# A change to a kernel

A Trainium2 kernel in Tile. Each change is traced through the code before it is run; then its result is given, and at the end why.

## The inputs

From the reference program:

~~~python
D_MODEL = 2048
BATCH = 1
SEQ = 256
DEPTH = 1
D_FF = 5632
FFN_RES_SCALE = 0.5
FOURIER_WIDTH = D_MODEL // 2
FOURIER_GROUPS = 4
FOURIER_GROUP_DIM = FOURIER_WIDTH // FOURIER_GROUPS
LRU_WIDTH = D_MODEL // 2
LRU_HEADS = 8
LRU_HEAD_DIM = LRU_WIDTH // LRU_HEADS
LRU_C = 8.0
N_DIRECTIONS = 2
CONV_WIDTH = 4
CONV_PAD_LEFT = 2
CONV_PAD_RIGHT = CONV_WIDTH - 1 - CONV_PAD_LEFT
N_BRANCHES = 2
IN_WIDTH = FOURIER_WIDTH + 2 * LRU_WIDTH + N_BRANCHES * D_MODEL
RMS_EPS = 1e-6
kernel_name = 'hybrid_fnet_rglru_macaron_encoder'
_drawn_inputs = setup_inputs
def setup_inputs(seed: int = 0) -> dict:
    key = jax.random.key(seed)
    ks = jax.random.split(key, 24)
    L, D, F = DEPTH, D_MODEL, D_FF
    H, Hd = LRU_HEADS, LRU_HEAD_DIM
    def nrm(k, shape, fan_in):
        return jax.random.normal(k, shape, jnp.float32) * (fan_in ** -0.5)
    def gain(k, shape):
        return 1.0 + 0.01 * jax.random.normal(k, shape, jnp.float32)
    def bias(k, shape):
        return 0.01 * jax.random.normal(k, shape, jnp.float32)
    a_c = jax.random.uniform(ks[14], (L, N_DIRECTIONS, H, Hd), jnp.float32, 0.9, 0.999)
    s_lam = a_c ** (1.0 / LRU_C)
    lru_lambda = jnp.log(s_lam) - jnp.log1p(-s_lam)
    return {
        'x': jax.random.normal(ks[0], (BATCH, SEQ, D), jnp.float32),
        'ffn1_norm': gain(ks[1], (L, D)),
        'ffn1_w_gate': nrm(ks[2], (L, D, F), D),
        'ffn1_w_up': nrm(ks[3], (L, D, F), D),
        'ffn1_w_down': nrm(ks[4], (L, F, D), F),
        'mix_norm': gain(ks[5], (L, D)),
        'w_in': nrm(ks[6], (L, D, IN_WIDTH), D),
        'b_gates': bias(ks[7], (L, N_BRANCHES, D)),
        'conv_w': nrm(ks[8], (L, CONV_WIDTH, LRU_WIDTH), CONV_WIDTH),
        'conv_b': bias(ks[9], (L, LRU_WIDTH)),
        'lru_wa': nrm(ks[10], (L, N_DIRECTIONS, H, Hd, Hd), Hd),
        'lru_ba': bias(ks[11], (L, N_DIRECTIONS, H, Hd)),
        'lru_wx': nrm(ks[12], (L, N_DIRECTIONS, H, Hd, Hd), Hd),
        'lru_bx': bias(ks[13], (L, N_DIRECTIONS, H, Hd)),
        'lru_lambda': lru_lambda,
        'proj_a': nrm(ks[15], (L, FOURIER_WIDTH, D), FOURIER_WIDTH),
        'proj_b': nrm(ks[16], (L, LRU_WIDTH, D), LRU_WIDTH),
        'w_out': nrm(ks[17], (L, D, D), D),
        'ffn2_norm': gain(ks[18], (L, D)),
        'ffn2_w_gate': nrm(ks[19], (L, D, F), D),
        'ffn2_w_up': nrm(ks[20], (L, D, F), D),
        'ffn2_w_down': nrm(ks[21], (L, F, D), F),
        'final_norm': gain(ks[22], (D,)),
    }
def setup_inputs(seed=0):
    import zlib
    import numpy as np
    out = dict(_drawn_inputs(seed))
    spreads = {}
    factors = {'ffn1_norm': 8.0,
     'mix_norm': 23.437,
     'b_gates': 46.238,
     'lru_ba': 64.0,
     'lru_bx': 53.038,
     'ffn2_norm': 63.893,
     'final_norm': 32.016,
     'conv_b': 8.0}
    for name, (base, spread) in spreads.items():
        noise = np.random.default_rng([zlib.crc32(name.encode()), seed]).standard_normal(out[name].shape)
        drawn = base * np.exp(spread * noise) if base else spread * noise
        out[name] = __import__('jax').numpy.asarray(drawn.astype(out[name].dtype))
    for name, factor in factors.items():
        out[name] = (out[name] * factor).astype(out[name].dtype)
    return out
~~~

## The kernel

This version passes the check below.

~~~python
from contextlib import ExitStack
import concourse.bass as bass
import concourse.tile as tile
from concourse import mybir
from concourse._compat import with_exitstack
F32 = mybir.dt.float32
F32R = mybir.dt.float32r
AF = mybir.ActivationFunctionType
ALU = mybir.AluOpType
P = 128
T = 256
D = 2048
F = 5632
KD = D // P
KF = F // P
NH = 8
EPS = 1e-6
CH = 16
PC = 8
WARM = 10
X_AFTER = {1: 4, 2: 8, 4: 12}
HT = 130
NB = F // 512
SPLIT = [0] + [3, 4] * 5
GROUPS_DN = [(2, 4)] + [(1, KF)] * (KD // 2 - 2)
def pair_order(s):
    rest, seven = list(range(s, 8)), list(range(s))
    out = [rest.pop(0)]
    while rest or seven:
        if len(rest) > len(seven) + 1 or not seven:
            out.append(rest.pop(0))
        else:
            out.append(seven.pop(0))
            if rest:
                out.append(rest.pop(0))
    return out
C_G1, C_GM, C_G2, C_GF = 0, 16, 32, 48
C_BG = 64
C_CW = 96
C_CB = 128
C_BA = 136
C_BX = 152
C_LAM = 168
NPAR = 184
@with_exitstack
def encoder_kernel(ctx: ExitStack, tc, xT, par, tab, gu1, dn1, win, gates_w, proj, wout, gu2, dn2, eye, outT):
    nc = tc.nc
    ACT, DVE, PE, SP = nc.scalar, nc.vector, nc.tensor, nc.sync
    no_sync = mybir.DependencyInfo(mybir.DependencyClass.NoSync, mybir.DependencyReason.DATA)
    def traced():
        return nc.cur_bb.bb.instructions
    def keep_order(start):
        last = {}
        for i in traced()[start:]:
            if i.engine in last:
                tc.add_manual_dep(i, last[i.engine].name, no_sync, reason="the program's order")
            last[i.engine] = i
    const = ctx.enter_context(tc.tile_pool(name="const", bufs=1))
    wraw = ctx.enter_context(tc.tile_pool(name="wraw", bufs=3))
    unit = ctx.enter_context(tc.tile_pool(name="unit", bufs=35))
    wspl = ctx.enter_context(tc.tile_pool(name="wspl", bufs=8))
    work = ctx.enter_context(tc.tile_pool(name="work", bufs=2))
    psum = ctx.enter_context(tc.tile_pool(name="psum", bufs=4, space=bass.MemoryType.PSUM))
    dram = ctx.enter_context(tc.tile_pool(name="dram", bufs=1, space=bass.MemoryType.DRAM))
    pr = const.tile([P, NPAR], F32, name="pr")
    ones = const.tile([P, P], F32, name="ones")
    DVE.memset(ones, 1.0)
    sp8 = const.tile([P, 16], F32, name="sp8")
    nsp8 = const.tile([P, 16], F32, name="nsp8")
    ACT.copy(sp8, ones[:, 0:16])
    ident = const.tile([P, P], F32, name="ident")
    def unit_tile(dt, shape=(P, 2, 512), name="u"):
        return unit.tile(list(shape), dt, tag="u", name=name)
    class Residual:
        def __init__(self):
            self.new()
        def new(self):
            self.tiles = [unit_tile(F32, (P, 4, T), name="x") for _ in range(KD // 4)]
        def __getitem__(self, key):
            p, k, t = key
            if isinstance(k, int):
                return self.tiles[k // 4][p, k % 4, t]
            assert k.start // 4 == (k.stop - 1) // 4
            return self.tiles[k.start // 4][p, k.start % 4:k.start % 4 + k.stop - k.start, t]
        def put(self, to):
            for i, t in enumerate(self.tiles):
                SP.dma_start(to[:, 4 * i:4 * i + 4, :], t)
        def get(self, src):
            self.new()
            for i, t in enumerate(self.tiles):
                SP.dma_start(t, src[:, 4 * i:4 * i + 4, :])
    x = Residual()
    def new_ps():
        return psum.tile([P, 2, 512], F32, tag="ps", name="ps")
    def col(c):
        return pr[:, c:c + 1]
    warm = new_ps()
    for i in range(WARM):
        PE.matmul(warm[:, 0, 0:P], lhsT=ones, rhs=ones, start=True, stop=True)
    streams = [("gu1", gu1), ("dn1", dn1), ("win", win), ("gates", gates_w), ("proj", proj), ("wout", wout),
               ("gu2", gu2), ("dn2", dn2)]
    chunks, items, first_item = [], [], {}
    for nm, ap in streams:
        first_item[nm] = len(items)
        for c in range(ap.shape[0]):
            if nm in ("gu1", "gu2"):
                blk, n = divmod(c, 8)
                seven = pair_order(SPLIT[blk])[n] < SPLIT[blk]
                items.append((len(chunks), "seven" if seven else "eight" if SPLIT[blk] else "plain"))
            else:
                items += [(len(chunks), h) for h in range(CH // PC)]
            chunks.append(ap[c])
    raws, pieces = {}, {}
    st = {"load": 0, "prep": 0}
    def load_upto(c):
        while st["load"] <= min(c, len(chunks) - 1):
            r = wraw.tile([P, CH * P], F32, tag="raw", name="raw")
            if st["load"] == 0:
                SP.dma_start(pr[:, 0:C_BG], par[:, 0:C_BG])
                SP.dma_start(x[:, 0:2, :], xT[:, 0:2, :])
                SP.dma_start(r[:, 0:4 * P], chunks[0][:, 0:4 * P])
                SP.dma_start(x[:, 2:4, :], xT[:, 2:4, :])
                SP.dma_start(r[:, 4 * P:8 * P], chunks[0][:, 4 * P:8 * P])
                SP.dma_start(r[:, 8 * P:16 * P], chunks[0][:, 8 * P:16 * P])
            elif st["load"] <= 4:
                c = st["load"]
                half = CH * P // 2
                SP.dma_start(r[:, 0:half], chunks[c][:, 0:half])
                SP.dma_start(r[:, half:], chunks[c][:, half:])
                if c in X_AFTER:
                    k = X_AFTER[c]
                    SP.dma_start(x[:, k:k + 4, :], xT[:, k:k + 4, :])
                if c == 4:
                    SP.dma_start(pr[:, C_BG:], par[:, C_BG:])
            else:
                SP.dma_start(r, chunks[st["load"]])
            raws[st["load"]] = r
            st["load"] += 1
    def hi_lo(src, cuts=((0, 2),), pool=None):
        hi, lo = ((pool or wspl).tile([P, 2, 512], F32R, tag="u" if pool else "w", name=n) for n in ("whi", "wlo"))
        for a, b in cuts:
            ACT.copy(hi[:, a:b, :], src[:, a:b, :])
            DVE.tensor_tensor(lo[:, a:b, :], src[:, a:b, :], hi[:, a:b, :].bitcast(F32), ALU.subtract)
        return hi, lo
    def prep_eight(r, first, pool=None):
        out = {}
        for i, names in ((0, ("B12", "B11")), (2, ("B21", "B22"))):
            hi, lo = hi_lo(r[:, i:i + 2, :], ((0, 1), (1, 2)) if first and i == 0 else ((0, 2),), pool)
            for k, n in enumerate(names):
                out[n] = (hi[:, k, :], lo[:, k, :])
        return out
    def prep_seven(r, out):
        b13, b22, t24h, t13h = (unit_tile(F32R, name=n) for n in ("bh", "b22", "t24h", "t13h"))
        t13, t24 = unit_tile(F32, name="t13"), unit_tile(F32, name="t24")
        ACT.copy(b13, r[:, 1:3, :])
        ACT.copy(b22[:, 0, :], r[:, 3, :])
        DVE.tensor_tensor(t13, r[:, 0:4:3, :], r[:, 1::-1, :], ALU.subtract)
        DVE.tensor_tensor(t24[:, 0, :], r[:, 3, :], t13[:, 0, :], ALU.subtract)
        DVE.tensor_tensor(t24[:, 1, :], r[:, 2, :], t24[:, 0, :], ALU.subtract)
        out["B22"] = (b22[:, 0, :], b22[:, 1, :])
        def rest():
            ACT.copy(t24h, t24)
            ACT.copy(t13h, t13)
            DVE.tensor_tensor(b22[:, 1, :], r[:, 3, :], b22[:, 0, :].bitcast(F32), ALU.subtract)
            for names, src, hi in ((("B11", "B21"), r[:, 1:3, :], b13), (("T2", "T4"), t24, t24h), (("T1", "T3"), t13, t13h)):
                lo = unit_tile(F32R, name="lo")
                DVE.tensor_tensor(lo, src, hi.bitcast(F32), ALU.subtract)
                for k, n in enumerate(names):
                    out[n] = (hi[:, k, :], lo[:, k, :])
        return rest
    def prep_upto(q, between=None):
        while st["prep"] <= min(q, len(items) - 1):
            i = st["prep"]
            c, kind = items[i]
            load_upto(c + 2)
            r = raws[c].rearrange("p (s w) -> p s w", s=4)
            if kind == "seven":
                pieces[i] = {}
                rest = prep_seven(r, pieces[i])
                if between is not None:
                    between()
                rest()
            elif kind in ("eight", "plain"):
                pieces[i] = prep_eight(r, i == 0, unit if kind == "plain" and c % 2 else None)
            else:
                hi, lo = hi_lo(r[:, 2 * kind:2 * kind + 2, :])
                pieces[i] = tuple(z.rearrange("p a w -> p (a w)") for z in (hi, lo))
            st["prep"] += 1
            if st["prep"] == len(items) or items[st["prep"]][0] != c:
                del raws[c]
    LOOK = 2
    def run_stream(nm, ops, tile0=0, hooks={}):
        base = first_item[nm] + tile0 // PC
        for q0 in range(0, len(ops), PC):
            q = base + q0 // PC
            prep_upto(q + LOOK)
            hooks.get(q0 // PC, lambda: None)()
            hi, lo = pieces.pop(q)
            group = ops[q0:q0 + PC]
            for t, (o, mv, first, last, done, wide) in enumerate(group):
                w = hi[:, t * P:(t + 1) * P]
                if wide:
                    PE.matmul(o[:, 0:512], lhsT=w, rhs=mv(0, 512), start=first, stop=False)
                else:
                    PE.matmul(o[:, 0:256], lhsT=w, rhs=mv(0, 256), start=first, stop=False)
                    PE.matmul(o[:, 0:256], lhsT=w, rhs=mv(256, 512), start=False, stop=False)
            for t, (o, mv, first, last, done, wide) in enumerate(group):
                PE.matmul(o[:, 0:256], lhsT=lo[:, t * P:(t + 1) * P], rhs=mv(0, 256), start=False, stop=last)
            for op in group:
                if op[4] is not None:
                    op[4]()
    class Pair:
        def __init__(self):
            self.ps = None
        def side(self, i):
            def get():
                if self.ps is None:
                    self.ps = new_ps()
                return self.ps[:, i, :]
            return get
    class Lazy:
        def __init__(self, get):
            self.get, self.v = get, None
        def __getitem__(self, k):
            if self.v is None:
                self.v = self.get()
            return self.v[k]
    def pair_ops(jobs, cut=None, wide=True, each=False):
        n = len(jobs[0][0])
        cut = cut or n
        sides = []
        for m0, m1, done in jobs:
            pair = Pair()
            for i, movs in enumerate((m0, m1)):
                if each:
                    pair = Pair()
                    last = lambda done=done, pair=pair, i=i: done(pair.ps, i)
                else:
                    last = (lambda done=done, pair=pair: done(pair.ps)) if i else None
                sides.append((Lazy(pair.side(i)), movs, last))
        ops = []
        for k0 in range(0, n, cut):
            for o, movs, done in sides:
                for k in range(k0, k0 + cut):
                    ops.append((o, movs[k], k == 0, k == n - 1, done if k == n - 1 else None, wide))
        return ops
    def mov(tile_, i):
        return lambda a, b: tile_[:, i, a:b]
    def gather(ps, scale=None, name="t"):
        s = work.tile([P, 2, T], F32, tag="s", name="s")
        ACT.copy(s, ps[:, :, 256:512])
        t = work.tile([P, 2, T], F32, tag="t", name=name, bufs=3)
        DVE.tensor_tensor(t, ps[:, :, 0:256], s, ALU.add)
        return t
    def times_r(out, t, R):
        DVE.tensor_tensor(out, t, R.unsqueeze(1).to_broadcast([P, 2, T]), ALU.mult)
    def split_to(src, hi, lo):
        ACT.copy(hi, src)
        DVE.tensor_tensor(lo, src, hi.bitcast(F32), ALU.subtract)
    def gain_split(j, cg, mt):
        for i in range(2):
            k = 2 * j + i
            ACT.activation(mt[:, i, 0:256], x[:, k, :], AF.Copy, scale=col(cg + k))
            DVE.scalar_tensor_tensor(mt[:, i, 256:512], x[:, k, :], col(cg + k),
                                     mt[:, i, 0:256].bitcast(F32), ALU.mult, ALU.subtract)
    def sq_acc(j, acc):
        sq = acc if j == 0 else work.tile([P, 2, T], F32, tag="sq", name="sq")
        ACT.activation(sq, x[:, 2 * j:2 * j + 2, :], AF.Square)
        if j:
            DVE.tensor_tensor(acc, acc, sq, ALU.add)
    def rms_scale(acc):
        ps = new_ps()
        for i in range(2):
            PE.matmul(ps[:, 0, 0:256], lhsT=ones, rhs=acc[:, i, :], start=i == 0, stop=i == 1)
        ss = work.tile([P, 2, T], F32, tag="s", name="ss")
        ms, sd = ss[:, 0, :], ss[:, 1, :]
        DVE.tensor_scalar(ms, ps[:, 0, 0:256], 1.0 / D, EPS, ALU.mult, ALU.add)
        ACT.activation(sd, ms, AF.Sqrt)
        ye = work.tile([P, 2, T], F32, tag="t", name="ye", bufs=3)
        y, e = ye[:, 0, :], ye[:, 1, :]
        DVE.reciprocal(y, sd)
        DVE.tensor_tensor(e, ms, y, ALU.mult)
        DVE.tensor_tensor(e, e, y, ALU.mult)
        DVE.tensor_scalar(e, e, -0.5, 1.5, ALU.mult, ALU.add)
        R = work.tile([P, T], F32, tag="R", name="R")
        DVE.tensor_tensor(R, y, e, ALU.mult)
        return R
    def new_acc():
        return work.tile([P, 2, T], F32, tag="acc", name="acc")
    BANKS = ("P3", "P2", "P4", "X", "P1", "P6", "P5", "P7")
    EIGHT = [("P3", "A11", "B12"), ("P3", "A12", "B22"), ("P2", "A11", "B11"), ("P2", "A12", "B21"),
             ("P4", "A21", "B11"), ("P4", "A22", "B21"), ("X", "A21", "B12"), ("X", "A22", "B22")]
    SEVEN = [("P3", "S4", "B22"), ("P2", "A12", "B21"), ("P4", "A22", "T4"), ("P1", "A11", "B11"), ("P6", "S2", "T2"),
             ("P5", "S1", "T1"), ("P7", "S3", "T3")]
    def act_part(norm, p, name):
        i = int(name[1:])
        if name[0] == "S":
            t = norm.sm[p]
            return tuple(t[:, z, P * (i - 1):P * i] for z in range(2))
        row, k = i // 10 - 1, i % 10 - 1
        t = norm.m[p]
        return tuple(t[:, k, 256 * z + P * row:256 * z + P * (row + 1)] for z in range(2))
    def gate_up(nm, norm, hooks, gd, cols_at):
        base = first_item[nm]
        pb = [new_ps() for _ in range(4)]
        bank = {n: pb[i // 2][:, i % 2, :] for i, n in enumerate(BANKS)}
        late, ready, EARLY = [], [], 4
        def combine(b, n):
            g = late[0](n)
            if n == 4:
                late.pop(0)
                ready.append((b, g))
        def block(b):
            R = norm.cols
            a, d, g = (unit_tile(F32, name=n) for n in ("ga", "gd", "gb"))
            if SPLIT[b] == 0:
                def evict(n):
                    ACT.copy((a if n in ("P2", "P4") else d)[:, int(n in ("P4", "X")), :], bank[n])
                def rest(step):
                    if step < 2:
                        ACT.activation(a[:, step, :], a[:, step, :], AF.Silu, scale=norm.cols[:, step:step + 1])
                    if step > 2:
                        i = step - 3
                        DVE.scalar_tensor_tensor(g[:, i, :], d[:, i, :], norm.cols[:, i:i + 1], a[:, i, :], ALU.mult, ALU.mult)
                    return g
                return evict, rest
            c = unit_tile(F32, name="gc")
            xt = work.tile([P, 2 * T], F32, tag="s", name="xt")
            to = {"X": xt, "P3": d[:, 1, :], "P2": a[:, 0, :], "P1": g[:, 0, :], "P4": d[:, 0, :], "P6": a[:, 1, :],
                  "P5": c[:, 1, :], "P7": c[:, 0, :]}
            def evict(n):
                ACT.copy(to[n], bank[n])
            def add_to(o, t):
                nc.gpsimd.dma_start(o, t, accum_op=ALU.add)
            def both(t):
                return t.to_broadcast([P, 2, 512])
            def rest(step):
                if step == 0:
                    DVE.tensor_tensor(a, a, both(g[:, 0:1, :]), ALU.add)
                    DVE.tensor_tensor(xt, xt, c[:, 1, :], ALU.add)
                    DVE.tensor_tensor(c, c, both(a[:, 1:2, :]), ALU.add)
                elif step == 1:
                    add_to(d, c)
                    add_to(xt, c[:, 0, :])
                elif step == 2:
                    ACT.activation(a[:, 0, :], a[:, 0, :], AF.Silu, scale=R[:, 0:1])
                elif step == 3:
                    ACT.activation(d[:, 0, :], d[:, 0, :], AF.Silu, scale=R[:, 1:2])
                    DVE.scalar_tensor_tensor(g[:, 0, :], d[:, 1, :], R[:, 0:1], a[:, 0, :], ALU.mult, ALU.mult)
                else:
                    DVE.scalar_tensor_tensor(g[:, 1, :], xt, R[:, 1:2], d[:, 0, :], ALU.mult, ALU.mult)
                return g
            return evict, rest
        def turn(b, g):
            o = pb[3]
            for j in range(4):
                for h in range(2):
                    PE.transpose(o[:, j // 2, 256 * (j % 2) + P * h:256 * (j % 2) + P * (h + 1)],
                                        g[:, h, P * j:P * (j + 1)], ident)
            gt = unit_tile(F32, name="gt")
            ACT.copy(gt, o)
            ACT.dma_start(gd[b], gt)
        for b in range(NB):
            s = SPLIT[b]
            order = pair_order(s)
            todo = []
            for n, p in enumerate(order):
                prods = SEVEN if p < s else EIGHT
                if b == 0 and n == 0:
                    prods = sorted(prods, key=lambda z: z[1] in ("A12", "A22"))
                todo.append([(o, p, x, y) for o, x, y in prods])
            flat = [z[0] for w in todo for z in w]
            left = {o: flat.count(o) for o in set(flat)}
            begun, gone, out = set(), set(), []
            for n, w in enumerate(todo):
                q = base + 8 * b + n
                prep_upto(q + 1)
                hooks.get(8 * b + n, lambda: None)()
                if 8 * b + n == cols_at:
                    norm.columns(pb[2])
                parts = pieces.pop(q)
                for i, (o, p, x, y) in enumerate(w):
                    if b > 1 and n == 1 and i == 3:
                        turn(*ready.pop(0))
                    (xh, xl), (yh, yl) = act_part(norm, p, x), parts[y]
                    left[o] -= 1
                    for k, (lhs, rhs) in enumerate(((xh, yh), (xh, yl), (xl, yh))):
                        PE.matmul(bank[o], lhsT=lhs, rhs=rhs, start=o not in begun, stop=left[o] == 0 and k == 2)
                        begun.add(o)
                full = [o for i in range(0, 8, 2) for o in BANKS[i:i + 2] if o in left and left[o] == 0 and o not in gone
                        and all(left.get(z, 0) == 0 for z in BANKS[i:i + 2])]
                gone.update(full)
                if full and not out:
                    out.extend(block(b))
                    late.append(out[1])
                def empty(k):
                    for o in full[:k]:
                        out[0](o)
                    del full[:k]
                prep_upto(q + LOOK, lambda: empty(EARLY))
                empty(8)
                if b and n < 5:
                    combine(b - 1, n)
        return lambda n: combine(NB - 1, n), lambda: turn(*ready.pop(0))
    def ffn(gu_nm, dn_nm, norm, after, cols_at, hooks={}, last=None, dn_hooks={}):
        start = len(traced())
        gd = [dram.tile([P, 2, 512], F32, name=f"{dn_nm}_{b}") for b in range(NB)]
        G, raw_g = [], []
        def load_g(b):
            if b < NB:
                t = unit_tile(F32, name="gf")
                SP.dma_start(t, gd[b])
                raw_g.append(t)
        def split_g(b):
            if b < NB:
                for i in range(2):
                    G.append(unit_tile(F32R, name="G"))
                    split_to(raw_g[b][:, i, :].rearrange("p (a t) -> p a t", a=2), G[-1][:, :, 0:256], G[-1][:, :, 256:512])
        hooks = dict(hooks) | {8 * NB - 4: lambda: load_g(0), 8 * NB - 3: lambda: load_g(1), 8 * NB - 1: lambda: split_g(0)}
        combine, turn = gate_up(gu_nm, norm, hooks, gd, cols_at)
        def ahead(t):
            def run():
                if t < 5:
                    combine(t)
                if t in (1, 5):
                    turn()
                load_g(t + 2)
                split_g(t + 1)
            return run
        dn_hooks = dict(dn_hooks) | {2 * t: ahead(t) for t in range(NB)}
        movs = [(lambda a, b, k=k: G[k // 2][:, k % 2, a:b]) for k in range(KF)]
        jobs = []
        for j in range(KD // 2):
            def done(ps, j=j):
                residual(ps, j, 0.5)
                after(j)
            jobs.append((movs, movs, done))
        def last_done(ps, i):
            k = KD - 2 + i
            DVE.scalar_tensor_tensor(x[:, k, :], ps[:, i, 0:256], 0.5, x[:, k, :], ALU.mult, ALU.add)
            last(i)
        ops, j = [], 0
        for n, cut in GROUPS_DN:
            if last and j == KD // 2 - 1:
                ops += pair_ops([(movs, movs, last_done)], wide=False, each=True)
            else:
                ops += pair_ops(jobs[j:j + n], cut)
            j += n
        run_stream(dn_nm, ops, 0, dn_hooks)
        keep_order(start)
    def residual(ps, j, scale):
        xs = x[:, 2 * j:2 * j + 2, :]
        s = work.tile([P, 2, T], F32, tag="s", name="s")
        ACT.activation(s, ps[:, :, 256:512], AF.Copy, scale=scale)
        DVE.tensor_tensor(s, s, xs, ALU.add)
        DVE.scalar_tensor_tensor(xs, ps[:, :, 0:256], scale, s, ALU.mult, ALU.add)
    def root_columns(tot, y):
        ms, e = (work.tile([P, 2], F32, tag=n, name=n, bufs=1) for n in ("sm1", "sm3"))
        DVE.tensor_scalar(ms, tot[:, 0:2, 0], 1.0 / D, EPS, ALU.mult, ALU.add)
        ACT.activation(y, ms, AF.Sqrt)
        DVE.reciprocal(y, y)
        DVE.tensor_tensor(e, y, y, ALU.mult)
        DVE.scalar_tensor_tensor(e, e, -0.5, ms, ALU.mult, ALU.mult)
        DVE.scalar_tensor_tensor(y, e, 1.5, y, ALU.add, ALU.mult)
    class Norm:
        def __init__(self, cg):
            self.cg, self.m, self.R, self.acc, self.sm, self.cols = cg, [], None, None, {}, None
        def moving(self, j):
            mt = unit_tile(F32R, name="m")
            gain_split(j, self.cg, mt)
            self.m.append(mt)
        def square(self, j):
            if j == 0:
                self.acc = new_acc()
            sq_acc(j, self.acc)
        def sums(self, p):
            xg = work.tile([P, 2, T], F32, tag="t", name="xg", bufs=3)
            for i in range(2):
                ACT.activation(xg[:, i, :], x[:, 2 * p + i, :], AF.Copy, scale=col(self.cg + 2 * p + i))
            sf = work.tile([P, 4, P], F32, tag="s", name="sf")
            a11, a21, a12, a22 = (xg[:, k, P * h:P * (h + 1)] for k in range(2) for h in range(2))
            DVE.tensor_tensor(sf[:, 0, :], a21, a22, ALU.add)
            DVE.tensor_tensor(sf[:, 2, :], a11, a21, ALU.subtract)
            DVE.tensor_tensor(sf[:, 1, :], sf[:, 0, :], a11, ALU.subtract)
            DVE.tensor_tensor(sf[:, 3, :], a12, sf[:, 1, :], ALU.subtract)
            t = unit_tile(F32R, name="sm")
            split_to(sf.rearrange("p a t -> p (a t)"), t[:, 0, :], t[:, 1, :])
            self.sm[p] = t
        def columns(self, tot):
            for h in range(2):
                for i in range(2):
                    PE.matmul(tot[:, h, 0:1], lhsT=self.acc[:, i, h * P:(h + 1) * P], rhs=ones[:, 0:1],
                                     start=i == 0, stop=i == 1)
            self.cols = const.tile([P, 2], F32, name=f"cols{self.cg}")
            root_columns(tot, self.cols)
        def tile_ready(self, j):
            self.moving(j)
            self.square(j)
        def scale(self):
            if self.R is None:
                self.R = rms_scale(self.acc)
            return self.R
    def tables():
        tbc, tbt = unit_tile(F32, name="tbc"), unit_tile(F32, name="tbt")
        ACT.dma_start(tbc[:, :, 0:256], tab[:, :, 0:256])
        ACT.dma_start(tbt[:, :, 0:2 * HT], tab[:, :, 256:256 + 2 * HT])
        tch, tcos, tsin = (unit_tile(F32R, name=n) for n in ("tch", "tcos", "tsin"))
        split_to(tbc[:, :, 0:256], tch[:, :, 0:256], tch[:, :, 256:512])
        split_to(tbt[:, :, 0:HT], tcos[:, :, 0:HT], tcos[:, :, HT:2 * HT])
        split_to(tbt[:, :, HT:2 * HT], tsin[:, :, 0:HT], tsin[:, :, HT:2 * HT])
        return tch, tcos, tsin
    def decay():
        lam = pr[:, C_LAM:C_LAM + 16]
        ab = work.tile([P, 16], F32, tag="sm1", name="ab", bufs=1)
        ACT.activation(ab, lam, AF.Abs)
        ex = work.tile([P, 16], F32, tag="sm2", name="ex", bufs=1)
        ACT.activation(ex, ab, AF.Exp, scale=-1.0)
        dn = work.tile([P, 16], F32, tag="sm3", name="dn", bufs=1)
        DVE.tensor_scalar(dn, ex, 2.0, None, ALU.add)
        DVE.reciprocal(dn, dn)
        z = work.tile([P, 16], F32, tag="sm4", name="z", bufs=1)
        DVE.tensor_tensor(z, ex, dn, ALU.mult)
        z2 = work.tile([P, 16], F32, tag="sm5", name="z2", bufs=1)
        DVE.tensor_tensor(z2, z, z, ALU.mult)
        acc = work.tile([P, 16], F32, tag="sm6", name="pacc", bufs=1)
        DVE.memset(acc, 2.0 / 19)
        for n in range(17, 0, -2):
            DVE.tensor_tensor(acc, acc, z2, ALU.mult)
            DVE.tensor_scalar(acc, acc, 2.0 / n, None, ALU.add)
        DVE.tensor_tensor(acc, acc, z, ALU.mult)
        mx = work.tile([P, 16], F32, tag="sm7", name="mx", bufs=1)
        DVE.tensor_scalar(mx, lam, -1.0, 0.0, ALU.mult, ALU.max)
        DVE.tensor_tensor(mx, mx, acc, ALU.add)
        DVE.tensor_scalar(sp8, mx, 8.0, None, ALU.mult)
        DVE.tensor_scalar(nsp8, mx, -8.0, None, ALU.mult)
    def mix(nm, after):
        m, R_get = nm.m, nm.scale
        movs = [mov(m[k // 2], k % 2) for k in range(KD)]
        zhl, v, vhl, gl, gates, yhl = [], [], [], [], [], []
        def win_pairs(n, done):
            ops = []
            for j in range(n):
                ops += pair_ops([(movs, movs, lambda ps, j=j: done(j, ps))], KD // 2)
            return ops
        def rec_done(j, ps):
            R = R_get()
            t = gather(ps)
            zp = work.tile([P, 2, 260], F32, tag="zp", name="zp", bufs=1)
            DVE.memset(zp[:, :, 0:2], 0.0)
            DVE.memset(zp[:, :, 258:260], 0.0)
            times_r(zp[:, :, 2:258], t, R)
            if j % 2 == 0:
                v.append(unit_tile(F32, (P, 4, T), name="v"))
            vt = v[j // 2]
            vh = unit_tile(F32R, name="vh")
            for i in range(2):
                h = 2 * j + i
                o = vt[:, 2 * (j % 2) + i, :]
                w = [col(C_CW + 4 * h + k) for k in range(4)]
                ACT.activation(o, zp[:, i, 0:256], AF.Identity, scale=w[0], bias=col(C_CB + h))
                for k in range(1, 4):
                    DVE.scalar_tensor_tensor(o, zp[:, i, k:k + 256], w[k], o, ALU.mult, ALU.add)
            vs = vt[:, 2 * (j % 2):2 * (j % 2) + 2, :]
            split_to(vs, vh[:, :, 0:256], vh[:, :, 256:512])
            vhl.append(vh)
        def four_done(j, ps):
            t = gather(ps)
            times_r(t, t, R_get())
            zt = unit_tile(F32R, name="zt")
            split_to(t, zt[:, :, 0:256], zt[:, :, 256:512])
            zhl.append(zt)
        def gelu_done(j, ps):
            t = gather(ps)
            times_r(t, t, R_get())
            if j % 2 == 0:
                gl.append(unit_tile(F32, (P, 4, T), name="gl"))
            ACT.activation(gl[j // 2][:, 2 * (j % 2):2 * (j % 2) + 2, :], t, AF.Gelu_apprx_tanh)
        def gate_done(d, ps):
            t = gather(ps)
            times_r(t, t, R_get())
            if d % 2 == 0:
                gates.append(unit_tile(F32, (P, 4, T), name="gt"))
            for b in range(2):
                ACT.activation(gates[d // 2][:, 2 * (d % 2) + b, :], t[:, b, :], AF.Sigmoid, bias=col(C_BG + 16 * b + d))
        ahl = []
        def dft_channels(g):
            zt = zhl[g]
            ps = new_ps()
            for b in range(2):
                n = 0
                for k in range(2):
                    for z, t in ((0, 0), (0, 1), (1, 0)):
                        PE.matmul(ps[:, b, 0:256], lhsT=zt[:, k, 256 * z + b * P:256 * z + (b + 1) * P],
                                         rhs=tch[:, k, 256 * t:256 * (t + 1)], start=n == 0, stop=n == 5)
                        n += 1
            ab = unit_tile(F32R, name="ab")
            split_to(ps[:, :, 0:256], ab[:, :, 0:256], ab[:, :, 256:512])
            ahl.append((ab, ps))
        def dft_tokens(g):
            ab, ps = ahl[g]
            po = new_ps()
            for i, tabl in ((0, tcos), (1, tsin)):
                for k in range(2):
                    PE.matmul(po[:, i, 0:2 * HT], lhsT=ab[:, k, i * P:(i + 1) * P], rhs=tabl[:, k, 0:2 * HT],
                                     start=k == 0, stop=False)
                    PE.matmul(po[:, i, 0:HT], lhsT=ab[:, k, 256 + i * P:256 + (i + 1) * P], rhs=tabl[:, k, 0:HT],
                                     start=False, stop=k == 1)
            p128 = ps[0:1, 0, 256:256 + HT]
            n = 0
            for k in range(2):
                for z, t in ((0, 0), (0, 1), (1, 0)):
                    c0 = 256 * z + P
                    PE.matmul(p128, lhsT=ab[:, k, c0:c0 + 1], rhs=tcos[:, k, t * HT:(t + 1) * HT],
                                     start=n == 0, stop=n == 5)
                    n += 1
            s = work.tile([P, 2, T], F32, tag="s", name="s")
            pq = work.tile([P, 2, T], F32, tag="t", name="pq", bufs=3)
            y = work.tile([P, 2, T], F32, tag="t", name="y", bufs=3)
            ACT.copy(s[:, :, 0:HT], po[:, :, HT:2 * HT])
            DVE.tensor_tensor(pq[:, :, 0:HT], po[:, :, 0:HT], s[:, :, 0:HT], ALU.add)
            DVE.memset(pq[0:1, 1, 0:HT], 0.0)
            DVE.tensor_tensor(y[:, 0, 0:129], pq[:, 0, 0:129], pq[:, 1, 0:129], ALU.subtract)
            DVE.tensor_tensor(y[:, 1, 0:129], pq[:, 0, 0:129], pq[:, 1, 0:129], ALU.add)
            ACT.copy(y[0:1, 1, 0:129], p128[:, 0:129])
            ACT.copy(y[:, :, 129:256], y[:, ::-1, 127:0:-1])
            ACT.copy(y[0:1, :, 129:256], y[0:1, :, 127:0:-1])
            yt = unit_tile(F32R, name="ya")
            split_to(y, yt[:, :, 0:256], yt[:, :, 256:512])
            yhl.append(yt)
        def gelu_dft_done(j, ps):
            gelu_done(j, ps)
            if j < 3:
                dft_channels(j + 1)
            dft_tokens(j)
        ri, us, yb = {}, {}, []
        def lru_gate_done(h, which, ps):
            if (which, h // 2) not in ri:
                ri[which, h // 2] = unit_tile(F32, (P, 2, 2, T), name="ri")
            o = ri[which, h // 2]
            for d in range(2):
                ACT.activation(o[:, h % 2, d, :], ps[:, d, 0:256], AF.Sigmoid, bias=col((C_BA, C_BX)[which] + 2 * h + d))
        def lru_tanh(h):
            if h % 2 == 0:
                us[h // 2] = unit_tile(F32, (P, 2, 2, T), name="uu")
            for d in range(2):
                ACT.activation(us[h // 2][:, h % 2, d, :], ri[0, h // 2][:, h % 2, d, :], AF.Tanh,
                               scale=sp8[:, 2 * h + d:2 * h + d + 1])
        def lru_exp(h):
            for d in range(2):
                r = ri[0, h // 2][:, h % 2, d, :]
                ACT.activation(r, r, AF.Exp, scale=nsp8[:, 2 * h + d:2 * h + d + 1])
        def lru_root(p):
            a, u, ig = (z.rearrange("p a b t -> p (a b t)") for z in (ri[0, p], us[p], ri[1, p]))
            q = unit_tile(F32, (P, 4 * T), name="q")
            DVE.tensor_tensor(q, a, a, ALU.mult)
            DVE.scalar_tensor_tensor(u, q, 1.0, u, ALU.add, ALU.mult)
            ACT.activation(u, u, AF.Sqrt)
            DVE.tensor_tensor(u, u, ig, ALU.mult)
        def lru_scan(h):
            a, u = ri[0, h // 2][:, h % 2, :, :], us[h // 2][:, h % 2, :, :]
            vv = v[h // 4][:, h % 4, :]
            DVE.tensor_tensor(u, u, vv.unsqueeze(1).to_broadcast([P, 2, T]), ALU.mult)
            DVE.tensor_tensor_scan(u[:, 0, :], a[:, 0, :], u[:, 0, :], 0.0, ALU.mult, ALU.add)
            DVE.tensor_tensor_scan(u[:, 1, ::-1], a[:, 1, ::-1], u[:, 1, ::-1], 0.0, ALU.mult, ALU.add)
        def lru_out(p):
            u = us[p]
            y = work.tile([P, 2, T], F32, tag="t", name="yr", bufs=3)
            DVE.tensor_tensor(y, u[:, :, 0, :], u[:, :, 1, :], ALU.add)
            DVE.tensor_tensor(y, y, gl[p // 2][:, 2 * (p % 2):2 * (p % 2) + 2, :], ALU.mult)
            yt = unit_tile(F32R, name="yb")
            split_to(y, yt[:, :, 0:256], yt[:, :, 256:512])
            yb.append(yt)
        lru_hooks = {}
        for c in range(2):
            q = 144 * (c + 1) // PC + 1
            for n, f in enumerate([(lru_tanh, h) for h in range(4 * c, 4 * c + 4)] +
                                  [(lru_exp, h) for h in range(4 * c, 4 * c + 4)] +
                                  [(lru_root, p) for p in range(2 * c, 2 * c + 2)] +
                                  [(g, z) for p in range(2 * c, 2 * c + 2)
                                   for g, z in ((lru_scan, 2 * p), (lru_scan, 2 * p + 1), (lru_out, p))]):
                lru_hooks[q + n] = lambda f=f: f[0](f[1])
        run_stream("win", win_pairs(4, four_done), 0)
        tch, tcos, tsin = tables()
        run_stream("win", win_pairs(4, rec_done), 128)
        dft_channels(0)
        run_stream("win", win_pairs(4, gelu_dft_done), 256)
        ops = []
        for d in range(KD):
            ops += pair_ops([(movs, movs, lambda ps, d=d: gate_done(d, ps))], KD // 2)
            if d < NH:
                mv = [mov(vhl[d // 2], d % 2)]
                for which in range(2):
                    ops += pair_ops([(mv, mv, lambda ps, h=d, which=which: lru_gate_done(h, which, ps))], wide=False)
        run_stream("gates", ops, 0, lru_hooks)
        mg = []
        ops = []
        for d in range(KD):
            def done(ps, d=d):
                t = gather(ps)
                DVE.tensor_tensor(t, t, gates[d // 2][:, 2 * (d % 2):2 * (d % 2) + 2, :], ALU.mult)
                g = work.tile([P, T], F32, tag="g", name="mgd")
                DVE.tensor_tensor(g, t[:, 0, :], t[:, 1, :], ALU.add)
                if d % 2 == 0:
                    mg.append(unit_tile(F32R, name="mg"))
                split_to(g, mg[d // 2][:, d % 2, 0:256], mg[d // 2][:, d % 2, 256:512])
            ops += pair_ops([([mov(yhl[k // 2], k % 2) for k in range(8)], [mov(yb[k // 2], k % 2) for k in range(8)], done)])
        run_stream("proj", ops)
        ops = []
        for j in range(KD // 2):
            def done(ps, j=j):
                residual(ps, j, 1.0)
                after(j)
            mvs = [mov(mg[k // 2], k % 2) for k in range(KD)]
            ops += pair_ops([(mvs, mvs, done)], KD // 2)
        run_stream("wout", ops)
    n1 = Norm(C_G1)
    load_upto(2)
    for j in range(2):
        n1.moving(j)
        prep_upto(j)
    def each(f, js):
        return lambda: [f(j) for j in js]
    hooks = {0: each(n1.moving, [2, 3]), 1: each(n1.moving, [4, 5]), 2: each(n1.moving, [6]), 3: each(n1.moving, [7]),
             4: each(n1.square, range(3)), 5: each(n1.square, range(3, 6)), 6: each(n1.square, range(6, 8)),
             7: lambda: ACT.dma_start(ident, eye), 8: each(n1.sums, [3])}
    hooks |= {k: (lambda k=k, h=h: (h(), n1.sums(k - 3))) for k, h in list(hooks.items()) if 3 <= k <= 5}
    nm = Norm(C_GM)
    ffn("gu1", "dn1", n1, nm.tile_ready, 8, hooks, dn_hooks={14: lambda: x.get(xT), 30: decay})
    n2 = Norm(C_G2)
    mix(nm, n2.tile_ready)
    acc = new_acc()
    sums = []
    def gain(k):
        ACT.activation(x[:, k, :], x[:, k, :], AF.Copy, scale=col(C_GF + k))
    def final_pair(j):
        if j == KD // 2 - 1:
            return
        sq_acc(j, acc)
        if j == 0:
            ACT.activation(nsp8[:, 0:1], acc[:, 0, 0:1], AF.Sqrt)
        gain(2 * j)
        gain(2 * j + 1)
    def add_sums(t, start, stop):
        for h in range(2):
            PE.matmul(sums[0][:, h, 0:1], lhsT=t[:, h * P:(h + 1) * P], rhs=ones[:, 0:1], start=start, stop=stop)
    def final_last(i):
        k = KD - 2 + i
        sq = work.tile([P, 2, T], F32, tag="sq", name="sq")
        if i == 0:
            sums.append(new_ps())
            ACT.activation(sq[:, 0, :], x[:, k, :], AF.Square)
            DVE.tensor_tensor(acc[:, 0, :], acc[:, 0, :], sq[:, 0, :], ALU.add)
        else:
            DVE.tensor_tensor(sq[:, 0, :], x[:, k, :], x[:, k, :], ALU.mult)
            add_sums(sq[:, 0, :], False, True)
        gain(k)
    def sums_so_far():
        add_sums(acc[:, 0, :], True, False)
        add_sums(acc[:, 1, :], False, False)
    xd = dram.tile([P, KD, T], F32, name="xd")
    ffn("gu2", "dn2", n2, final_pair, 2, {2 + p: (lambda p=p: n2.sums(p)) for p in range(4)} | {6: lambda: x.put(xd)},
        last=final_last, dn_hooks={14: lambda: x.get(xd), 86: sums_so_far})
    tot = sums[0]
    y = work.tile([P, 2], F32, tag="sm2", name="sm2", bufs=1)
    root_columns(tot, y)
    Rp = new_ps()[:, 0, 0:256]
    dg = work.tile([P, T], F32, tag="R", name="dg")
    for h in range(2):
        DVE.tensor_scalar(dg[:, h * P:(h + 1) * P], ident, y[:, h:h + 1], None, ALU.mult)
        PE.matmul(Rp[:, h * P:(h + 1) * P], lhsT=ones, rhs=dg[:, h * P:(h + 1) * P], start=True, stop=True)
    for j in range(KD // 2):
        xs = x[:, 2 * j:2 * j + 2, :]
        DVE.tensor_tensor(xs, xs, Rp.unsqueeze(1).to_broadcast([P, 2, T]), ALU.mult)
        SP.dma_start(outT[:, 2 * j:2 * j + 2, :], xs)
def kernel(**inputs):
    import numpy as np
    import concourse.bacc as bacc
    from concourse.bass_utils import run_bass_kernel_spmd
    a = {k: np.asarray(v) for k, v in inputs.items()}
    def tiles(w):
        k, n = w.shape
        return w.reshape(k // P, P, n // P, P).transpose(2, 0, 1, 3)
    def chunked(t):
        t = t.reshape(-1, P, P)
        return np.ascontiguousarray(t.reshape(-1, CH, P, P).transpose(0, 2, 1, 3).reshape(-1, P, CH * P))
    def per_part(v):
        return v.reshape(-1, P).T
    def pairs(t):
        t = t.reshape(-1, 2, 2, KD // 2, P, P)
        return t.transpose(0, 2, 1, 3, 4, 5).reshape(-1, P, P)
    def gate_up(n):
        g, u = (a[f"{n}_w_{z}"][0].reshape(8, 2, P, NB, 512) for z in ("gate", "up"))
        out = np.empty((NB, 8, P, 4, 512), np.float32)
        for b in range(NB):
            for i, p in enumerate(pair_order(SPLIT[b])):
                for k, (z, h) in enumerate(((u, 0), (g, 0), (g, 1), (u, 1))):
                    out[b, i, :, k] = z[p, h, :, b]
        return out.reshape(NB * 8, P, CH * P)
    def down(n):
        t = tiles(a[f"{n}_w_down"][0])
        out, d = [], 0
        for c, cut in GROUPS_DN:
            g = t[2 * d:2 * (d + c)].reshape(2 * c, KF // cut, cut, P, P)
            out.append(g.transpose(1, 0, 2, 3, 4).reshape(-1, P, P))
            d += c
        return chunked(np.concatenate(out))
    w = a["w_in"][0]
    order = np.concatenate([256 * g + np.concatenate([np.arange(P + 1), np.arange(255, P, -1)]) for g in range(4)])
    four, rec, gelu, gts = (tiles(z) for z in (w[:, :1024][:, order], w[:, 1024:2048], w[:, 2048:3072], w[:, 3072:]))
    win = chunked(np.concatenate([pairs(four), pairs(rec), pairs(gelu)], axis=0))
    gts = pairs(np.stack([gts[:16], gts[16:]], axis=1)).reshape(16, 32, P, P)
    wa = a["lru_wa"][0].transpose(1, 0, 2, 3)
    wx = a["lru_wx"][0].transpose(1, 0, 2, 3)
    lru = np.concatenate([wa, wx], axis=1)
    gates = chunked(np.concatenate([np.concatenate([gts[:NH], lru], axis=1).reshape(-1, P, P),
                                    gts[NH:].reshape(-1, P, P)], axis=0))
    proj = chunked(np.stack([tiles(a["proj_a"][0][order]), tiles(a["proj_b"][0])], axis=1))
    cw = a["conv_w"][0].reshape(4, NH, P).transpose(2, 1, 0).reshape(P, 32)
    def heads(v):
        return v[0].reshape(2, NH, P).transpose(2, 1, 0).reshape(P, 16)
    par = np.concatenate([
        per_part(a["ffn1_norm"][0]), per_part(a["mix_norm"][0]), per_part(a["ffn2_norm"][0]), per_part(a["final_norm"]),
        per_part(a["b_gates"][0]), cw, per_part(a["conv_b"][0]),
        heads(a["lru_ba"]), heads(a["lru_bx"]), heads(a["lru_lambda"]),
    ], axis=1)
    cs = np.arange(256)
    kept = cs[:P + 1]
    rows = np.concatenate([cs[:P], cs[P:P + 1], cs[:P:-1]])
    def angle(i, j):
        return 2.0 * np.pi * ((i[:, None] * j[None, :]) % 256) / 256.0
    tab = np.concatenate([np.cos(angle(rows, kept)), np.sin(angle(rows, kept[1:P])),
                          np.cos(angle(cs, cs[:HT])), np.sin(angle(cs, cs[:HT]))], axis=1) / 16.0
    tab = tab.astype(np.float32).reshape(2, P, 256 + 2 * HT).transpose(1, 0, 2)
    xT = a["x"][0].T.reshape(KD, P, T).transpose(1, 0, 2)
    arrays = {
        "xT": xT, "par": par, "tab": tab,
        "gu1": gate_up("ffn1"), "dn1": down("ffn1"),
        "win": win, "gates_w": gates, "proj": proj, "wout": chunked(pairs(tiles(a["w_out"][0]))),
        "gu2": gate_up("ffn2"), "dn2": down("ffn2"),
    }
    arrays["eye"] = np.eye(P, dtype=np.float32)
    arrays = {k: np.ascontiguousarray(v) for k, v in arrays.items()}
    nc = bacc.Bacc("TRN2", target_bir_lowering=False, num_devices=1, dynamic_dma_scratch_size=1024)
    args = [nc.dram_tensor(k, v.shape, mybir.dt.from_np(v.dtype), kind="ExternalInput").ap() for k, v in arrays.items()]
    out = nc.dram_tensor("outT", (P, KD, T), F32, kind="ExternalOutput").ap()
    with tile.TileContext(nc) as tc:
        encoder_kernel(tc, *args, out)
    r = run_bass_kernel_spmd(nc, [arrays], core_ids=[0])
    got = r.results[0]["outT"]
    return np.ascontiguousarray(got.transpose(2, 1, 0).reshape(1, T, D))
~~~

## The check

Each version is built for the chip and then run in the instruction-level simulator with its race detector on. The run must end, and the outputs must be finite and agree with the reference within bounds. A version can fail by a data race, a semaphore race, a deadlock, NaN or inf, wrong values, a read of memory that it has not written, or a refusal by the build. The simulator fills memory that was never written with NaN and refuses most reads of bytes that still belong to an earlier tile. Tile gives a tile its slot at its first write; tiles of one tag take their slots in the order in which the code first writes them, while other ready work may be reordered; a deadlock over slots is found when the kernel is built. The race detector takes semaphore waits and drains, with what follows from them, as order. Queue order serves between TensorE's matmuls and transposes, except in the row-tile case below; on another engine it does not order a compute instruction's write after an earlier compute instruction's read, whatever the distance. It also counts as data races, when nothing orders them, two engines on one PSUM bank and 32-partition quadrant, reads included; two matmuls from different row tiles of one tiling mode into one bank and quadrant; and two Pool instructions in which different Q7 cores both read or both write the same 16 partitions, the cores being counted from each operand's start partition. A wait on an engine's compute instruction covers its earlier compute instructions. Most reads of SBUF or PSUM bytes last written under another tensor's name are refused, padding included.

## Change 1, to the kernel above

~~~diff
--- before.py
+++ after.py
@@ -21,8 +21,8 @@
 X_AFTER = {1: 4, 2: 8, 4: 12}
 HT = 130
 NB = F // 512
-SPLIT = [0] + [3, 4] * 5
-GROUPS_DN = [(2, 4)] + [(1, KF)] * (KD // 2 - 2)
+SPLIT = [0] + [4] * 10
+GROUPS_DN = [(3, 4)] + [(1, KF)] * (KD // 2 - 3)
 def pair_order(s):
     rest, seven = list(range(s, 8)), list(range(s))
     out = [rest.pop(0)]
@@ -189,11 +189,14 @@
             if st["prep"] == len(items) or items[st["prep"]][0] != c:
                 del raws[c]
     LOOK = 2
-    def run_stream(nm, ops, tile0=0, hooks={}):
+    def run_stream(nm, ops, tile0=0, hooks={}, later=False):
         base = first_item[nm] + tile0 // PC
+        waiting = []
         for q0 in range(0, len(ops), PC):
             q = base + q0 // PC
             prep_upto(q + LOOK)
+            if waiting and q0 // PC % 2:
+                waiting.pop(0)()
             hooks.get(q0 // PC, lambda: None)()
             hi, lo = pieces.pop(q)
             group = ops[q0:q0 + PC]
@@ -207,7 +210,9 @@
             for t, (o, mv, first, last, done, wide) in enumerate(group):
                 PE.matmul(o[:, 0:256], lhsT=lo[:, t * P:(t + 1) * P], rhs=mv(0, 256), start=False, stop=last)
             for op in group:
-                if op[4] is not None:
+                if op[4] is not None and later and q0 + PC < len(ops):
+                    waiting.append(op[4])
+                elif op[4] is not None:
                     op[4]()
     class Pair:
         def __init__(self):
@@ -402,8 +407,8 @@
                 if b and n < 5:
                     combine(b - 1, n)
         return lambda n: combine(NB - 1, n), lambda: turn(*ready.pop(0))
-    def ffn(gu_nm, dn_nm, norm, after, cols_at, hooks={}, last=None, dn_hooks={}):
-        start = len(traced())
+    def ffn(gu_nm, dn_nm, norm, after, cols_at, hooks={}, last=None, dn_hooks={}, start=None):
+        start = len(traced()) if start is None else start
         gd = [dram.tile([P, 2, 512], F32, name=f"{dn_nm}_{b}") for b in range(NB)]
         G, raw_g = [], []
         def load_g(b):
@@ -427,7 +432,7 @@
                 load_g(t + 2)
                 split_g(t + 1)
             return run
-        dn_hooks = dict(dn_hooks) | {2 * t: ahead(t) for t in range(NB)}
+        dn_hooks = dict(dn_hooks) | {3 * t: ahead(t) for t in range(NB)}
         movs = [(lambda a, b, k=k: G[k // 2][:, k % 2, a:b]) for k in range(KF)]
         jobs = []
         for j in range(KD // 2):
@@ -446,7 +451,7 @@
             else:
                 ops += pair_ops(jobs[j:j + n], cut)
             j += n
-        run_stream(dn_nm, ops, 0, dn_hooks)
+        run_stream(dn_nm, ops, 0, dn_hooks, True)
         keep_order(start)
     def residual(ps, j, scale):
         xs = x[:, 2 * j:2 * j + 2, :]
@@ -713,6 +718,7 @@
             mvs = [mov(mg[k // 2], k % 2) for k in range(KD)]
             ops += pair_ops([(mvs, mvs, done)], KD // 2)
         run_stream("wout", ops)
+    start = len(traced())
     n1 = Norm(C_G1)
     load_upto(2)
     for j in range(2):
@@ -725,7 +731,7 @@
              7: lambda: ACT.dma_start(ident, eye), 8: each(n1.sums, [3])}
     hooks |= {k: (lambda k=k, h=h: (h(), n1.sums(k - 3))) for k, h in list(hooks.items()) if 3 <= k <= 5}
     nm = Norm(C_GM)
-    ffn("gu1", "dn1", n1, nm.tile_ready, 8, hooks, dn_hooks={14: lambda: x.get(xT), 30: decay})
+    ffn("gu1", "dn1", n1, nm.tile_ready, 8, hooks, dn_hooks={14: lambda: x.get(xT), 30: decay}, start=start)
     n2 = Norm(C_G2)
     mix(nm, n2.tile_ready)
     acc = new_acc()
~~~

### Trace

1. The diff, hunk by hunk.
- `SPLIT` becomes 0 then ten 4s. This alters the gate/up block order on device and host, and the operand tiles of tag "u".
- `GROUPS_DN` becomes `(3, 4)` plus five `(1, KF)`. This alters the PSUM "ps" tiles open at once and the host weight order.
- `run_stream` gains `later` and `waiting`. Callbacks that evict PSUM are put off to a later odd piece.
- `ffn` gains `start`, which widens the range of `keep_order`.
- The `ahead` hooks move from keys `2 * t` to `3 * t`.
- The dn stream passes `True`, and the first ffn takes a `start` recorded before `n1`.

2. Gate/up order. `pair_order(4)` gives 4, 0, 5, 1, 6, 2, 7, 3, and the host packs with the same function. Block 1 now needs `sm[0]` at n=1 and `sm[3]` at n=7. In ffn1, hooks 3 to 5 run `sums(0..2)` and hook 8 runs `sums([3])`, before the matmuls of block 1, n=0. In ffn2, hooks 2 to 5 make all four. Every seven-kind operand therefore exists before its read. The 4-split block already occurred at even b, so its bank completion pattern is not new.

3. Down-projection count. The first group has 3 jobs x 2 sides x 44 = 264 ops, or 33 pieces. Each cut of 4 takes 6 x 4 = 24 ops, or 3 pieces. Five single jobs take 88 ops, or 11 pieces each: 33 + 55 = 88 pieces, and 704 / 8 = 88. The job sum is 3 + 5 = 8. On the host, `KF // cut` is 11 for the first group and 1 for the rest, with the same side order. The weights match.

4. Does G arrive in time? Pieces 3t to 3t+2 read k = 4t to 4t+3, that is `G[2t]` and `G[2t+1]`. `split_g(0)` runs at the last gate/up trip, and `ahead(t)` runs `split_g(t + 1)` at piece 3t. For t=4, piece 12 reads G[8] and G[9], made at piece 9. For t=10, piece 30 reads G[20] and G[21], made at piece 27. On the DRAM side, `turn` for block 9 falls at t=1 and for block 10 at t=5. `load_g(9)` is at t=7 and `load_g(10)` at t=8. Each write precedes its load in the program.

5. PSUM slots. Three pairs take the slots of `pb[0..2]`, free after their evictions, while `pb[3]` stays until `turn` at piece 15. That makes four of four buffers. Job 3 starts at piece 33 and needs a slot then. `pb[3]` has been emptied by its `ACT.copy(gt, o)` since piece 15, so one is available.

6. Deferred callbacks. Jobs 0, 1 and 2 end in pieces 30, 31 and 32, and they are popped at 31, 33 and 35. Job 3 ends in 43 and pops at 45, with job 4 in another slot from 44. Job 6 ends in 76 and pops at 77. Job 7 begins at op 616. Its side 0 ends at op 659, piece 82, so `last_done(0)` pops at 83. That call appends `sums`, and `sums_so_far` at 86 reads it afterwards. Side 1 ends in piece 87, where `q0 + PC < len(ops)` is false, so it runs at once. The list is empty by then, so no callback is lost.

7. Hook dictionary. `dict(dn_hooks) | {3 * t: ahead(t) for t in range(NB)}` lets the right side win. Its keys are 0, 3, ..., 30. ffn1 passes `{14: x.get(xT), 30: decay}`. Formerly the keys were 0, 2, ..., 20, so 14 was overwritten by `ahead(7)` and 30 survived. Now 14 survives and 30 is replaced by `ahead(10)`.

8. Key 14 first. `x.get(xT)` now executes: four fresh "u" tiles are loaded while the old x tiles have had their last reads (`sums` at gate/up hook 8). `xT` is the original x, which ffn1 has not yet changed, since the first residual is at piece 31. In ffn2, `x.put(xd)` at hook 6 precedes `x.get(xd)` at 14. Late live tiles come to 22 G + 4 x + 8 m = 34 of 35. The values hold.

9. Key 30. Is `decay` called anywhere else? Its only use is that dictionary entry. It alone runs `DVE.tensor_scalar(sp8, mx, 8.0, ...)` and `DVE.tensor_scalar(nsp8, mx, -8.0, ...)`. `sp8` has an earlier write, `ACT.copy(sp8, ones[:, 0:16])`, so `lru_tanh` would read 1.0 in every column, which is finite but wrong. `nsp8` has no earlier write at all.

10. Who reads `nsp8`? `lru_exp` uses `scale=nsp8[:, 2 * h + d:2 * h + d + 1]` in the "gates" stream, for h=0 first. The one remaining write is `ACT.activation(nsp8[:, 0:1], ...)` in `final_pair`, which is inside ffn2, after `mix`, and covers only one column. So the first access to `nsp8` is a read of bytes nobody wrote. If that read were let through, the NaN fill would enter the exponentials and the scan.

11. Remaining place: the widened `keep_order`. It adds same-engine edges from earlier to later instructions in traced order. The slot uses of steps 5 and 8 can be met in that order, so no cycle appears from the printed lines.

12. Weighing. The lost `decay` is certain on every schedule. Both the wrong `sp8` and the unwritten `nsp8` follow from it, and the read of the unwritten tile is what a check would stop at, ahead of a NaN output or a value comparison. The forecast is a failure by reading memory never written, at `lru_exp`. NaN is the next likeliest label.

Verdict before the run: it reads memory that it has not written, or goes out of bounds (chance of passing: 2 in 100).

### Result

The version read memory that it had not written, or went out of bounds.

~~~text
RuntimeError: Attempt to read data for sbuf tensor nsp8_79 (id: 9) accessed memory that's uninitialized
~~~

## Trying a fix

Steps 7, 9 and 10 found this fault: `nsp8_79`, id 9 in the message, is the tile that only the displaced `decay` at key 30 fills before `lru_exp`. The repair gives `decay` a key that `3 * t` never takes; 32 is free, with no deferred eviction.

~~~diff
--- before.py
+++ after.py
@@ -732,5 +732,5 @@
     hooks |= {k: (lambda k=k, h=h: (h(), n1.sums(k - 3))) for k, h in list(hooks.items()) if 3 <= k <= 5}
     nm = Norm(C_GM)
-    ffn("gu1", "dn1", n1, nm.tile_ready, 8, hooks, dn_hooks={14: lambda: x.get(xT), 30: decay}, start=start)
+    ffn("gu1", "dn1", n1, nm.tile_ready, 8, hooks, dn_hooks={14: lambda: x.get(xT), 32: decay}, start=start)
     n2 = Norm(C_G2)
     mix(nm, n2.tile_ready)
~~~

Key 32 survives the merge and lies inside the 88 pieces, so `decay` fills all 16 columns of `sp8` and `nsp8` before `mix`. Its `work` tags stay serial and it takes no "u" or PSUM slot. The remaining risk is what the read hid: the newly active `x.get` at 14. It fits in program order, so a pass is likely. Chance of passing: 86 in 100.

The patched version passed the check.

The pass confirms that `decay` at key 32 fills `sp8` and `nsp8` in time; the patched version was not run on a chip. The patch cures the fault, adds no synchronization of its own and gives up no part of the change; `decay` merely comes two pieces later than key 30. The merge line could instead run both callbacks of a shared key. No hunk was tested alone.

## Why change 1 failed

Python's dictionary union decides the case, by the code: on a shared key the right side's value stays. The refusal of unwritten bytes is the simulator's. Before the change the keys `2 * t` ended at 20, so `decay` at key 30 survived the merge. A chip would be harmed too (not run): the lambda-derived decay is never computed, `sp8` stays 1.0 from `ACT.copy(sp8, ones[:, 0:16])`, and `nsp8` holds leftover bytes.

The trace in hindsight. Steps 7, 9 and 10 decided it and hold. Recounted: 33 + 55 = 88 pieces, G[8] and G[9] made at piece 9, pops at 31, 33, 35, 45 and 77, `last_done(0)` at 83. The wrong `sp8` named beside the other tile has the same cause and is mended with it. The patched version keeps the all-4 `SPLIT`, `(3, 4)`, `start=start`, the deferred callbacks and the surviving `x.get` at key 14, so the doubts of steps 2, 5, 6, 8 and 11 close for the simulator. Step 11 rested on the printed order without following each edge.

To carry over. When a change alters generated hook keys, or the caller's dictionary that they are merged over, list both key sets and check which caller entries are now overwritten and which newly survive. For each lost hook, find who else writes the tiles it filled.
